# A change to a kernel

A Trainium2 kernel in raw Bass for eight cores. Each change is traced through the code before it is run; then its result is given, and at the end why.

## The inputs

From the reference program:

~~~python
D_MODEL = 1024
BATCH = 2
SEQ = 8192
DEPTH = 2
CHUNK = 64
N_MIXERS = 2
CONV_WIDTH = 3
N_HEADS = 16
HEAD_DIM = D_MODEL // N_HEADS
LEFT_CHUNKS = 8
BAND = (LEFT_CHUNKS + 1) * CHUNK
MAX_REL_DIST = 256
N_REL = 2 * MAX_REL_DIST + 1
D_FF = (((8 * D_MODEL + 2) // 3 + 255) // 256) * 256
N_CONV_LAYERS = (DEPTH + N_MIXERS - 1) // N_MIXERS
N_ATTN_LAYERS = DEPTH // N_MIXERS
N_ADA = 6
RMS_EPS = 1e-6
NEG_INF = -1e30
def setup_inputs(seed: int = 0) -> dict:
    key = jax.random.key(seed)
    ks = jax.random.split(key, 14)
    f32 = jnp.float32
    sd = D_MODEL ** -0.5
    x = jax.random.normal(ks[0], (BATCH, SEQ, D_MODEL), f32)
    c = jax.random.normal(ks[1], (BATCH, D_MODEL), f32)
    ada_w = jax.random.normal(ks[2], (DEPTH, D_MODEL, N_ADA * D_MODEL), f32) * (0.5 * sd)
    ada_b = jax.random.normal(ks[3], (DEPTH, N_ADA * D_MODEL), f32) * 0.02
    norm_gains = 1.0 + 0.02 * jax.random.normal(ks[4], (DEPTH, 4, D_MODEL), f32)
    conv_w_in = jax.random.normal(ks[5], (N_CONV_LAYERS, D_MODEL, 3 * D_MODEL), f32) * sd
    conv_w = jax.random.normal(ks[6], (N_CONV_LAYERS, CONV_WIDTH, D_MODEL), f32) * (CONV_WIDTH ** -0.5)
    conv_w_out = jax.random.normal(ks[7], (N_CONV_LAYERS, D_MODEL, D_MODEL), f32) * sd
    attn_w_qkv = jax.random.normal(ks[8], (N_ATTN_LAYERS, D_MODEL, 3 * D_MODEL), f32) * sd
    attn_rel_bias = jax.random.normal(ks[9], (N_ATTN_LAYERS, N_HEADS, N_REL), f32) * 0.1
    attn_w_out = jax.random.normal(ks[10], (N_ATTN_LAYERS, D_MODEL, D_MODEL), f32) * sd
    ffn_w_gate_up = jax.random.normal(ks[11], (DEPTH, D_MODEL, 2 * D_FF), f32) * sd
    ffn_w_down = jax.random.normal(ks[12], (DEPTH, D_FF, D_MODEL), f32) * (D_FF ** -0.5)
    return {"x": x, "c": c, "ada_w": ada_w, "ada_b": ada_b, "norm_gains": norm_gains,
            "conv_w_in": conv_w_in, "conv_w": conv_w, "conv_w_out": conv_w_out,
            "attn_w_qkv": attn_w_qkv, "attn_rel_bias": attn_rel_bias, "attn_w_out": attn_w_out,
            "ffn_w_gate_up": ffn_w_gate_up, "ffn_w_down": ffn_w_down}
~~~

## The kernel

This version passes the check below. Parts that the changes do not touch are left out, as marked.

~~~python
import ml_dtypes
import numpy as np
import concourse.bass as bass
import concourse.mybir as mybir
from concourse import bacc
from concourse.bass_utils import run_bass_kernel_spmd
F32 = mybir.dt.float32
BF16 = mybir.dt.bfloat16
AF = mybir.ActivationFunctionType
ALU = mybir.AluOpType
D = 1024
KC = 8
NT = 512
NB = 4
DFF = 2816
JC = 22
NH = 16
TOK_CORE = 2048
HALO = 512
EPS = 1e-6
NEG = -30000.0
N_TILES = 5
N_TOK = N_TILES * NT
# ... lines 24 to 29 stand in the diff
KINDS = ("conv", "ffn0", "attn", "ffn1")
ADA = [("ada", L, v, half) for L in range(2) for v in range(6) for half in range(2)]
FIRST = [("cin", fc) for fc in range(KC)] + [("cout", n) for n in range(2)]
FIRST += [("gu", 0, jp) for jp in range(JC // 2)] + [("down", 0, n, gi) for n in range(2) for gi in range(3)]
SECOND = [(x, n) for x in "kvq" for n in range(2)] + [("aout", n) for n in range(2)]
SECOND += [("gu", 1, jp) for jp in range(JC // 2)] + [("down", 1, n, gi) for n in range(2) for gi in range(3)]
UNITS = ADA + FIRST + SECOND
UNIT_AT = {name: i for i, name in enumerate(UNITS)}
SECOND_AT = {name: i for i, name in enumerate(SECOND)}
def shape_of(name):
    if name[0] == "down":
        return DOWN[name[3]][1], 512
    return KC, 384 if name[0] == "cin" else 512
def down_of(n, chunk, L):
    return ("down", L, n, chunk // 8)
def norm_items(st, blocks=range(NB)):
    return [[("sq", st, b)] for b in blocks], [[("xn", st, b)] for b in blocks]
def conv_items(t):
# ... lines 48 to 50 left out
    more = {fc: [] for fc in range(KC)}
    for b in range(NB):
        more[1 + b].append(("sq", nxt, b))
        more[2 + b].append(("xn", nxt, b))
    if t == 0:
        for half in range(2):
            more[2 + half].append(("ada", 0, 2, half))
    elif t <= 3:
        L, sub = ((0, 1), (1, 0), (1, 1))[t - 1]
        for i in range(6):
            more[i].append(("ada", L, 3 * sub + i // 2, i % 2))
    for fc in range(KC):
        o += [("cin", t, fc)] + more[fc]
    for b in range(NB):
        o += [("tr", nxt, b), ("m2", st, 0, b, 0, KC), ("m2", st, 1, b, 0, KC), ("post", st, b)]
    return o
def ffn0_items(t):
# ... lines 68 to 70 left out
    for j in range(JC):
        o += [("g", st, j), ("u", st, j)]
        if j >= 3 and (j - 3) % 4 == 0 and (j - 3) // 4 < NB:
            o.append(("sq", nxt, (j - 3) // 4))
        if j >= 5 and (j - 5) % 4 == 0 and (j - 5) // 4 < NB:
            o.append(("xn", nxt, (j - 5) // 4))
    for b in range(NB):
        o += [("tr", nxt, b), ("m2", st, 0, b, 0, JC), ("m2", st, 1, b, 0, JC), ("post", st, b)]
    return o
def ffn1_items(t):
    st = ("ffn1", t)
    first = []
    for j in range(JC):
        first += [("g", st, j), ("u", st, j)]
    second = []
    for n in range(2):
        for b in range(NB):
            second += [("m2", st, n, b, 0, 11), ("m2", st, n, b, 11, JC)]
            if n and b:
                second.append(("post", st, b - 1))
    return first, second + [("post", st, NB - 1)]
def heads_items(t, beside):
# ... lines 93 to 100 stand in the diff
        if 3 <= i < n + 3:
            o.append(("pv", t, i - 3))
            if (i - 3) % 8 == 7:
                o.append(("norm", t, (i - 3) // 8))
        if i >= 4 and (i - 4) % 8 == 7:
            o.append(("tc", t, (i - 4) // 8))
    return o
def kvq_items(t, which):
    o = []
    for x in which:
        if x == "v":
            o += [("v", t, b, n) for n in range(2) for b in range(NB)]
        else:
            o += [(x, t, fc) for fc in range(KC)]
    return o
def attn_items():
    o = kvq_items(0, "kv")
    o[8:8] = [(x, ("attn", 1), b) for b in range(NB) for x in ("sq", "xn")]
    o += [("tr", ("attn", 1), i) for i in range(4)]
    o += kvq_items(1, "kqv")
    for t in range(1, N_TILES):
# ... lines 122 to 124 left out
        if t + 1 < N_TILES:
            nxt = ("attn", t + 1)
            prenorm = [(x, nxt, b) for b in range(NB) for x in ("sq", "xn")]
# ... lines 128 to 132 left out
        for b in range(NB):
            o += [("m2", st, 0, b, 0, KC), ("m2", st, 1, b, 0, KC), ("post", st, b)]
        after = kvq_items(t + 1, "kqv") if t + 1 < N_TILES else []
        for i in range(max(len(after), len(tail))):
            o += after[i:i + 1] + tail[i:i + 1]
        o += [("tr", ff, i) for i in range(4)]
    first, second = ffn1_items(N_TILES - 1)
    return o + first + second
def order():
    st = ("conv", 0)
    o = [("sq", st, 0), ("sq", st, 1), ("xn", st, 0), ("sq", st, 2), ("xn", st, 1), ("sq", st, 3), ("xn", st, 2), ("xn", st, 3)]
    o += [("ada", 0, v, half) for v in range(2) for half in range(2)]
    o += [("pre",)] + [("tr", st, i) for i in range(4)]
    for t in range(N_TILES):
        o += conv_items(t)
# ... lines 148 to 153 stand in the diff
def units_of(item):
    kind = item[0]
    if kind == "ada":
        return [item]
    if kind == "cin":
        return [("cin", item[2])]
    if kind in ("g", "u"):
        return [("gu", LAYER_SUB[item[1][0]][0], item[2] // 2)]
    if kind in ("k", "q"):
        return [(kind, item[2] // 4)]
    if kind == "v":
        return [("v", item[3])]
    if kind == "m2":
        _, st, n, b, c0, c1 = item
# ... lines 168 to 171 left out
        return [("down", LAYER_SUB[st[0]][0], n, gi) for gi, (j0, nj) in enumerate(DOWN) if j0 < c1 and j0 + nj > c0]
# ... lines 173 to 175 left out
class Loads:
    def __init__(self):
        self.key = []
        self.first, self.last, self.slot, self.before = {}, {}, {}, {}
        for i, item in enumerate(ORDER):
            for name in units_of(item):
                key = (name, tile_of(item)) if name in SECOND_AT else (name, None)
                if key not in self.first:
                    self.first[key] = i
                    self.key.append(key)
# ... lines 186 to 188 left out
        for key in self.key:
# ... lines 190 to 206 left out
class Blocks:
    def __init__(self):
        self.key = []
        self.slot, self.before, self.free = {}, {}, {}
        for i, item in enumerate(ORDER):
            if item[0] == "sq" and item[1][0] != "ffn1":
                key = ("pre",) + item[1:]
                self.free[key] = AT[("xn",) + item[1:]]
            elif item[0] == "post":
                key = item
                self.free[key] = i
                if item[1][0] == "attn":
                    self.free[key] = AT[("xn", ("ffn1", item[1][1]), item[2])]
# ... lines 220 to 225 left out
            self.key.append(key)
# ... lines 227 to 231 left out
class Count:
    def __init__(self, name, sem, step, known):
        self.name, self.sem, self.step, self.known = name, sem, step, known
        self.value = 0
        self.after = {}
    def add(self, event):
        self.value += self.step
        self.after[event] = self.value
        return self.step
    def at(self, event):
        return 1 if self.known is None else self.known[self.name][event]
class Waits:
    def __init__(self, engine):
        self.engine = engine
        self.passed = {}
    def wait_ge(self, count, event):
        value = count.at(event)
        if self.passed.get(count.name, 0) < value:
            self.passed[count.name] = value
            self.engine.wait_ge(count.sem, value)
class Banks:
    def __init__(self):
        self.owner = [[] for _ in range(8)]
        self.bank = {}
        self.turn = {}
    def take(self, key, pool):
        i = self.turn.get(pool, 0)
        self.turn[pool] = (i + 1) % len(pool)
        bank = pool[i]
        self.bank[key] = bank
        before, self.owner[bank] = self.owner[bank], [key]
# ... lines 263 to 275 stand in the diff
        self.nc = bacc.Bacc("TRN2", target_bir_lowering=False)
        self.counts = {}
        self.banks = Banks()
        self.declare()
        self.signals()
    def count(self, name, step=1):
        c = Count(name, self.nc.alloc_semaphore(name), step, self.known)
        self.counts[name] = c
        return c
    def dram_in(self, name, shape, dt=F32):
        return self.nc.dram_tensor(name, list(shape), dt, kind="ExternalInput").ap()
    def dram(self, name, shape, dt=F32):
        return self.nc.dram_tensor(name, list(shape), dt, kind="Internal").ap()
    def sb(self, name, shape, dt, at=None):
        size = int(np.prod(shape[1:])) * (4 if dt == F32 else 2)
        if at is None:
            at, self.top = self.top, self.top + -(-size // 32) * 32
            assert self.top <= 229344, (name, self.top)
        return self.nc.alloc_sbuf_tensor_at(name, list(shape), dt, offset=at)
    def declare(self):
# ... lines 296 to 304 left out
        self.bias_t = self.dram_in("bias_t", [NH, 128, 640])
# ... lines 306 to 310 left out
        self.x2 = self.dram("x2", [N_TOK, D])
        self.x3 = self.dram("x3", [N_TOK, D])
        self.wbf = self.dram("wbf", [len(SECOND), 128, KC * 512], BF16)
        self.nbias = self.dram("nbias", [NH, 128, 640])
        self.grow = self.dram("grow", [4, D])
        sb = self.sb
        self.top = 16512
        w0 = self.top
        self.slots = [sb("slot%d" % i, [128, 4096 if i < 15 else 3072], BF16) for i in range(17)]
        at = w0 + 11 * 8192
        self.KT = sb("KT", [128, KC, 2, NT], BF16, at=at)
        self.V = sb("V", [128, 2, NB, D], BF16, at=at + 16384)
        self.QT = sb("QT", [128, KC, NT], BF16, at=at + 32768)
# ... lines 324 to 335 stand in the diff
        self.u = [sb("u%d" % i, [128, 514], F32, at=a0 + 10240 + 2080 * i) for i in range(2)]
        self.brow = sb("brow", [128, 512], F32, at=a0 + 14400)
        self.gnrow = sb("gnrow", [128, 512], F32, at=a0 + 16448)
        self.nb = sb("nb", [128, 640], F32, at=a0 + 18496)
        self.hT = sb("hT", [128, KC, NT], BF16)
        self.xn = sb("xn", [128, NB, D], BF16)
        self.x = sb("x", [128, NX, D], F32)
        self.junk = sb("junk", [128, 512], BF16)
        self.tres = sb("tres", [128, 2, 512], F32)
        self.th = sb("th", [128, 2, 512], F32)
        self.G0 = sb("G0", [128, D], F32)
        self.AB = sb("AB", [128, 2, 2, 2, KC], F32)
        self.col = sb("col", [128, 4], F32)
# ... lines 349 to 355 left out
        self.one = sb("one", [128, 8], F32)
# ... lines 357 to 360 left out
        self.vpre = sb("vpre", [128, 2], F32)
        self.hpre = sb("hpre", [128, KC, 2], BF16)
        self.ones2 = sb("ones2", [128, 128], BF16)
        self.mrow = sb("mrow", [128, 512], BF16)
        self.ps = nc.alloc_psum_tensor("ps", [128, 8, 512], F32)
    def signals(self):
        c = self.count
        self.consts = c("consts", 16)
        self.xpre_in = c("xpre_in", 16)
        self.x_in = [c("x_in%d" % s, 16) for s in range(NX)]
        self.x_out = [c("x_out%d" % s, 16) for s in range(NX)]
        self.w_cast = [c("w_cast%d" % s, 16) for s in range(17)]
        self.w_load = [c("w_load%d" % s, 16) for s in range(RING)]
# ... lines 374 to 380 stand in the diff
        self.G_in = [c("G_in%d" % i, 16) for i in range(2)]
        self.mm = c("mm")
        self.c_tanh = c("c_tanh")
        self.sq_done = c("sq_done")
        self.xn_done = c("xn_done")
        self.hT_done = c("hT_done")
        self.row_copied = c("row_copied")
        self.v_copied = c("v_copied")
        self.t1_done = c("t1_done")
        self.vpre_done = c("vpre_done")
        self.h_sq = c("h_sq")
        self.tanh_done = c("tanh_done")
        self.kq_done = c("kq_done")
# ... lines 394 to 408 left out
        self.z_done = c("z_done")
        self.PT_done = c("PT_done")
        self.sum_inv = c("sum_inv")
        self.norm_done = c("norm_done")
        self.set_done = c("set_done")
        self.ms_done = c("ms_done")
        self.rstd_done = c("rstd_done")
        self.hrstd_done = c("hrstd_done")
        self.nb_done = c("nb_done")
    def st(self, c0, n=1):
        return self.stats[:, c0:c0 + n]
    def pre_col(self, st, b):
        return 8 * KINDS.index(st[0]) + b
    def post_col(self, st, b):
# ... lines 423 to 431 stand in the diff
    def key_of(self, name, item):
        return (name, tile_of(item)) if name in SECOND_AT else (name, None)
    def drained(self, key):
        kind = key[0]
        if kind == "tr":
            return [(self.hT_done, (key[1], 2 * key[2] + 1))]
        if kind == "pre":
            return [(self.hpre_done, KC - 1)]
        if kind == "ada":
            return [(self.gate_done, key)] if key[2] % 3 == 2 else [(self.row_copied, key)]
        if kind == "turn":
            return [(self.col_done if key[1][2] % 3 else self.ab_done, key[1])]
        if kind == "c":
            return [((self.act_done, ("conv", key[1], key[2])), (self.u_done, (key[1], key[2])), (self.v_copied, (key[1], key[2])))[key[3]]]
        if kind == "cp":
            return [(self.carry_done, ("pre", key[1]))]
        if kind == "m2":
            return [(self.tres_done, key[1:])]
        if kind == "g":
            return [(self.s_done, key[1:])]
        if kind == "u":
            return [(self.act_done, key[1:])]
        if kind in ("k", "q"):
            return [(self.kq_done, key)]
# ... lines 456 to 462 stand in the diff
            return [(self.ctx_done, key[1:])]
        return [(self.norm_done, key[1:])]
    def pe_program(self):
        e, w = self.nc.tensor, Waits(self.nc.tensor)
        ps, mm, banks = self.ps, self.mm, self.banks
        def after(keys):
            for key in keys:
                for count, event in self.drained(key):
                    w.wait_ge(count, event)
        def bank_of(key, pool):
            bank, before = banks.take(key, pool)
            after(before)
# ... lines 475 to 483 left out
        def ada(item, main):
# ... lines 485 to 487 left out
            W = unit(item, item)
            bank = bank_of(item, main)
            for kc in range(KC):
                ins = e.matmul(ps[0:1, bank, :], lhsT=self.c_bf[:, kc:kc + 1], rhs=W[:, kc, :], start=(kc == 0), stop=(kc == KC - 1))
            ins.then_inc(mm.sem, mm.add(item))
# ... lines 493 to 497 left out
            for c in range(4):
                ins = e.matmul(ps[:, bank, c:c + 1], lhsT=self.brow[0:1, c * 128:(c + 1) * 128], rhs=self.one[0:1, 0:1], start=True, stop=True)
            ins.then_inc(mm.sem, mm.add(("turn", item)))
        def pre(item):
            w.wait_ge(self.xn_done, "pre")
            bank = bank_of(item, TURN0)
            for kc in range(KC):
                ins = e.transpose(out=self.psb(bank)[:, kc * 128:(kc + 1) * 128], in_=self.act[:, kc // 4, kc % 4 * 128:kc % 4 * 128 + 128],
                                  identity=self.ident[:])
            ins.then_inc(mm.sem, mm.add(item))
        def tr(item, turn):
            _, st, i = item
            w.wait_ge(self.xn_done, (st, NB - 1))
            bank = bank_of(item, turn)
            for kk in range(2):
                kc = 2 * i + kk
                for b in range(NB):
                    ins = e.transpose(out=self.psb(bank)[:, kk * 512 + b * 128:kk * 512 + (b + 1) * 128], in_=self.xn[:, b, kc * 128:(kc + 1) * 128],
                                      identity=self.ident[:])
            ins.then_inc(mm.sem, mm.add(item))
        def hT_mm(key, W, c0, main):
            bank = bank_of(key, main)
            for kc in range(KC):
                ins = e.matmul(ps[:, bank, :], lhsT=W[:, kc, c0:c0 + 128], rhs=self.hT[:, kc, :], start=(kc == 0), stop=(kc == KC - 1))
            ins.then_inc(mm.sem, mm.add(key))
        def cin(item, main):
            _, t, fc = item
            w.wait_ge(self.hT_done, (("conv", t), KC - 1))
            W = unit(("cin", fc), item)
            for g in (2, 1, 0):
                hT_mm(("c", t, fc, g), W, g * 128, main)
            if t == 0:
                w.wait_ge(self.hpre_done, KC - 1)
                bank = bank_of(("cp", fc), main)
                for i, g in enumerate((1, 2)):
                    for kc in range(KC):
                        ins = e.matmul(ps[:, bank, 2 * i:2 * i + 2], lhsT=W[:, kc, g * 128:(g + 1) * 128], rhs=self.hpre[:, kc, :],
                                       start=(kc == 0), stop=(kc == KC - 1))
                ins.then_inc(mm.sem, mm.add(("cp", fc)))
        def m2(item, main):
            _, st, n, b, c0, c1 = item
            last = KC if st[0] in ("conv", "attn") else JC
            key = ("m2", st, n, b)
            bank = bank_of(key, main) if c0 == 0 else banks.bank[key]
            for name in units_of(item):
                W = unit(name, item)
                j0, nj = DOWN[name[3]] if name[0] == "down" else (0, KC)
                for j in range(max(c0, j0), min(c1, j0 + nj)):
# ... lines 546 to 552 left out
                    ins = e.matmul(ps[:, bank, :], lhsT=lhsT, rhs=W[:, j - j0, :], start=(j == 0), stop=(j == last - 1))
            ins.then_inc(mm.sem, mm.add(key if c1 == last else item))
        def gu(item, main):
            kind, st, j = item
            w.wait_ge(self.hT_done, (st, KC - 1))
            W = unit(("gu", LAYER_SUB[st[0]][0], j // 2), item)
            hT_mm(item, W, (j % 2) * 128 + (256 if kind == "u" else 0), main)
        def kq(item, main):
            kind, t, fc = item
            w.wait_ge(self.hT_done, (("attn", t), KC - 1))
            W = unit((kind, fc // 4), item)
            hT_mm(item, W, (fc % 4) * 128, main)
        def v(item, main):
            _, t, b, n = item
            w.wait_ge(self.hT_done, (("attn", t), KC - 1))
            W = unit(("v", n), item)
            bank = bank_of(item, main)
            for kc in range(KC):
# ... lines 571 to 593 stand in the diff
            w.wait_ge(self.exp_done, (t, i))
            bank = bank_of(item, TURN1)
            for j in range(5):
                ins = e.transpose(out=self.psb(bank)[:, j * 128:(j + 1) * 128], in_=self.P[:, i % 3, j * 128:(j + 1) * 128], identity=self.ident[:])
# ... lines 598 to 604 stand in the diff
                w.wait_ge(self.v_done, (t, NB - 1, 1))
            w.wait_ge(self.PT_done, (t, i))
            c0 = (2 * qb + h % 2) * 64
            for j in range(5):
                kb = qb + j
                rhs = self.V[:, (t - 1) % 2 if kb < NB else t % 2, kb % NB, h * 64:(h + 1) * 64]
                ins = e.matmul(ps[:, PV1[0], c0:c0 + 64], lhsT=self.PT[:, i % 2, j * 128:(j + 1) * 128], rhs=rhs, start=(j == 0), stop=(j == 4))
            ins.then_inc(mm.sem, mm.add(item))
        def turn_ctx(item):
            _, t, hp = item
            w.wait_ge(self.norm_done, (t, hp))
            bank = bank_of(item, TURN1)
            for qb in range(NB):
                ins = e.transpose(out=self.psb(bank)[:, qb * 128:(qb + 1) * 128], in_=self.pair[:, hp % 2, qb * 128:(qb + 1) * 128], identity=self.ident[:])
            ins.then_inc(mm.sem, mm.add(item))
        w.wait_ge(self.consts, "all")
        second = False
        for item in ORDER:
            kind = item[0]
            second = second or kind == "k"
            main, turn = (MAIN1, TURN1) if second else (MAIN0, TURN0)
# ... lines 626 to 641 left out
            elif kind == "S":
                scores(item)
# ... lines 644 to 649 left out
    def act_program(self):
        e, w = self.nc.scalar, Waits(self.nc.scalar)
        ps, mm, bank = self.ps, self.mm, self.banks.bank
        def sq(item):
# ... lines 654 to 662 left out
            e.activation(out=self.xn[:, b, :], in_=self.x[:, s, :], func=AF.Square, scale=1.0 / 32, accum_out=self.st(self.pre_col(st, b))).then_inc(
                self.sq_done.sem, self.sq_done.add((st, b)))
        def xn(item):
            _, st, b = item
            w.wait_ge(self.rstd_done, (st, b))
            e.activation(out=self.xn[:, b, :], in_=self.x[:, BLOCKS.of("pre", st, b), :], func=AF.Copy, scale=self.st(self.pre_col(st, b) + 4)).then_inc(
                self.xn_done.sem, self.xn_done.add((st, b)))
        def pre():
            w.wait_ge(self.xpre_in, "x")
            e.activation(out=self.act[:, 0:2, :], in_=self.tres[:], func=AF.Square, scale=1.0 / 32, accum_out=self.st(152)).then_inc(
                self.sq_done.sem, self.sq_done.add("pre"))
            w.wait_ge(self.rstd_done, "pre")
            e.activation(out=self.act[:, 0:2, :], in_=self.tres[:], func=AF.Copy, scale=self.st(153)).then_inc(
                self.xn_done.sem, self.xn_done.add("pre"))
        def tr(item):
# ... lines 678 to 685 left out
            for kk in range(2):
                kc = 2 * i + kk
                e.activation(out=self.hT[:, kc, :], in_=self.psb(bank[item])[:, kk * 512:(kk + 1) * 512], func=AF.Identity,
                             scale=self.AB[:, L, sub, 0, kc:kc + 1], bias=self.AB[:, L, sub, 1, kc:kc + 1]).then_inc(
                    self.hT_done.sem, self.hT_done.add((st, kc)))
        def ada(item):
# ... lines 692 to 696 left out
            e.copy(out=self.brow[0:1, :], in_=ps[0:1, bank[item], :]).then_inc(self.row_copied.sem, self.row_copied.add(item))
        def cin(item):
# ... lines 699 to 702 left out
            e.copy(out=self.vcopy[:], in_=ps[:, bank[("c", t, fc, 2)], :]).then_inc(self.v_copied.sem, self.v_copied.add((t, fc)))
            if t == 0:
# ... lines 705 to 707 left out
                e.copy(out=self.vpre[:], in_=ps[:, bank[("cp", fc)], 2:4]).then_inc(self.vpre_done.sem, self.vpre_done.add(fc))
# ... lines 709 to 711 left out
            e.activation(out=self.th[:, 0, :], in_=self.u[fc % 2][:, 2:514], func=AF.Copy, scale=self.cw[:, fc, 2:3]).then_inc(
                self.t1_done.sem, self.t1_done.add((t, fc)))
        def m2(item):
            _, st, n, b, c0, c1 = item
            if c1 != (KC if st[0] in ("conv", "attn") else JC):
# ... lines 717 to 722 left out
            e.activation(out=self.junk[:], in_=ps[:, bank[key], :], func=AF.Square, scale=1.0 / 32,
                         accum_out=self.st(self.post_col(st, b) + 4 * n)).then_inc(self.h_sq.sem, self.h_sq.add(key[1:]))
        def gate(item):
            _, st, j = item
            w.wait_ge(mm, item)
            if j >= 2:
                w.wait_ge(self.act_done, (st, j - 2))
            elif st[1] > (0 if st[0] == "ffn0" else 1):
                w.wait_ge(self.act_done, ((st[0], st[1] - 1), JC - 2 + j))
            e.activation(out=self.th[:, j % 2, :], in_=ps[:, bank[item], :], func=AF.Tanh, scale=0.5).then_inc(
                self.tanh_done.sem, self.tanh_done.add((st, j)))
        def kq(item):
            kind, t, fc = item
            w.wait_ge(mm, item)
            if kind == "k":
                ins = e.copy(out=self.KT[:, fc, t % 2, :], in_=ps[:, bank[item], :])
            else:
                ins = e.activation(out=self.QT[:, fc, :], in_=ps[:, bank[item], :], func=AF.Copy, scale=-0.125)
# ... lines 741 to 747 stand in the diff
            e.activation(out=self.P[:, i % 3, :], in_=self.z[:, i % 2, :], func=AF.Exp, bias=self.st(96 + i % 3), scale=-1.0,
                         accum_out=self.st(104 + 8 * (h // 2 % 2) + 2 * qb + h % 2)).then_inc(self.exp_done.sem, self.exp_done.add((t, i)))
        def ctx(item):
            _, t, hp = item
            w.wait_ge(mm, item)
            e.copy(out=self.ctxT[:, hp, :], in_=self.psb(bank[item])[:, 0:512]).then_inc(self.ctx_done.sem, self.ctx_done.add((t, hp)))
        junk = [None]
        tr_before, hT_before, row_before = {}, {}, {}
        turned, taken, row = None, None, None
        for item in ORDER:
            if item[0] == "sq" and item[2] == 0 and turned:
                tr_before[item[1]] = turned
            if item[0] == "tr":
# ... lines 761 to 772 left out
        e.activation(out=self.c_th[:], in_=self.c_sb[:], func=AF.Tanh, scale=0.5).then_inc(self.c_tanh.sem, self.c_tanh.add("c"))
        for item in ORDER:
# ... lines 775 to 777 left out
            elif kind == "xn":
                xn(item)
            elif kind == "pre":
                pre()
            elif kind == "tr":
                tr(item)
            elif kind == "ada":
                ada(item)
            elif kind == "cin":
                cin(item)
            elif kind == "m2":
                m2(item)
            elif kind == "g":
# ... lines 791 to 797 stand in the diff
    def dve_program(self):
        e, w = self.nc.vector, Waits(self.nc.vector)
        ps, mm, bank = self.ps, self.mm, self.banks.bank
        def pre(item):
            w.wait_ge(mm, item)
            w.wait_ge(self.ab_done, ("ada", 0, 0, 1))
            w.wait_ge(self.ab_done, ("ada", 0, 1, 1))
            for kc in range(KC):
                e.tensor_scalar(out=self.hpre[:, kc, :], in0=self.psb(bank[item])[:, kc * 128:kc * 128 + 2], scalar1=self.AB[:, 0, 0, 0, kc:kc + 1],
                                scalar2=self.AB[:, 0, 0, 1, kc:kc + 1], op0=ALU.mult, op1=ALU.add).then_inc(self.hpre_done.sem, self.hpre_done.add(kc))
        def ada(item):
            _, L, v, half = item
            sub = v // 3
            if v % 3 == 2:
# ... lines 812 to 814 left out
                e.tensor_tensor(out=self.brow[0:1, :], in0=ps[0:1, bank[item], :], in1=self.brow[0:1, :], op=ALU.add).then_inc(
# ... lines 816 to 821 left out
            src = ps[:, bank[("turn", item)], 0:4]
# ... lines 823 to 834 left out
        def cin(item):
            _, t, fc = item
            u = self.u[fc % 2]
            if t == 0:
                w.wait_ge(self.vpre_done, fc)
                e.scalar_tensor_tensor(out=self.carry[:, fc, :], in0=ps[:, bank[("cp", fc)], 0:2], scalar=self.cmask_sb[:, 0:1],
# ... lines 841 to 857 left out
            e.tensor_tensor(out=u[:, 2:514], in0=ps[:, bank[("c", t, fc, 1)], :], in1=self.vcopy[:], op=ALU.mult).then_inc(
# ... lines 859 to 870 left out
            if t and fc == 0:
                w.wait_ge(mm, ("m2", ("conv", t - 1), 1, NB - 1))
            e.tensor_tensor(out=self.act[:, fc, :], in0=ps[:, bank[("c", t, fc, 0)], :], in1=t1, op=ALU.mult).then_inc(
                self.act_done.sem, self.act_done.add(("conv", t, fc)))
        def up(item):
# ... lines 876 to 878 left out
            e.scalar_tensor_tensor(out=th, in0=th, scalar=1.0, in1=ps[:, bank[("g", st, j)], :], op0=ALU.add, op1=ALU.mult).then_inc(
# ... lines 880 to 885 left out
            e.scalar_tensor_tensor(out=self.act[:, j, :], in0=th, scalar=0.5, in1=ps[:, bank[item], :], op0=ALU.mult, op1=ALU.mult).then_inc(
# ... lines 887 to 891 left out
        def part(st, n, b):
            if st[0] == "ffn1":
                return self.tres[:, b % 2, :] if n else self.tres0[:, b, :]
            return self.tres[:, n, :]
        def m2(item):
            _, st, n, b, c0, c1 = item
            if c1 != (KC if st[0] in ("conv", "attn") else JC):
# ... lines 899 to 908 left out
            e.tensor_tensor(out=part(st, n, b), in0=ps[:, bank[key], :], in1=gate_rows(st)[:, n * 512:(n + 1) * 512], op=ALU.mult).then_inc(
                self.tres_done.sem, self.tres_done.add((st, n, b)))
        def post(item):
            _, st, b = item
            c, s = self.post_col(st, b), BLOCKS.of("post", st, b)
            w.wait_ge(self.hrstd_done, (st, b, 1))
            w.wait_ge(self.tres_done, (st, 1, b))
            w.wait_ge(self.x_in[s], item)
            for n in range(2):
                half = self.x[:, s, n * 512:(n + 1) * 512]
                e.scalar_tensor_tensor(out=half, in0=part(st, n, b), scalar=self.st(c + 12), in1=half, op0=ALU.mult, op1=ALU.add).then_inc(
                    self.x_new.sem, self.x_new.add((st, b, n)))
            posted[0] = (st, b)
        def v(item):
            _, t, b, n = item
            w.wait_ge(mm, item)
# ... lines 925 to 937 stand in the diff
            w.wait_ge(mm, item)
            if i >= 2:
                w.wait_ge(mm, ("pv", t, i - 2))
            e.tensor_copy(out=self.PT[:, i % 2, :], in_=self.psb(bank[item])[:, 0:640]).then_inc(self.PT_done.sem, self.PT_done.add((t, i)))
        def norm(item):
            _, t, hp = item
            c = 104 + 8 * (hp % 2)
            w.wait_ge(self.exp_done, (t, 8 * hp + 7))
            e.reciprocal(out=self.st(c + 16, 8), in_=self.st(c, 8)).then_inc(self.sum_inv.sem, self.sum_inv.add((t, hp)))
            w.wait_ge(self.sum_inv, (t, hp))
            w.wait_ge(mm, ("pv", t, 8 * hp + 7))
            if hp >= 2:
                w.wait_ge(mm, ("tc", t, hp - 2))
            e.tensor_tensor(out=self.pair[:, hp % 2, :].rearrange("p (h d) -> p h d", d=64), in0=ps[:, PV1[0], :].rearrange("p (h d) -> p h d", d=64),
# ... lines 952 to 956 left out
        for item in ORDER:
# ... lines 958 to 969 left out
        for item in ORDER:
            kind = item[0]
            if kind == "pre":
                pre(item)
            elif kind == "ada":
                ada(item)
            elif kind == "cin":
                cin(item)
            elif kind == "u":
                up(item)
            elif kind == "m2":
                m2(item)
            elif kind == "post":
# ... lines 983 to 989 stand in the diff
            elif kind == "norm":
                norm(item)
    def freed(self, w, key):
        before = LOADS.before[key]
        if before is None:
            return
        item = ORDER[LOADS.last[before]]
        if item[0] == "cin":
            item = ("cp", item[2]) if item[1] == 0 else ("c", item[1], item[2], 0)
        elif item[0] == "m2" and item[5] == (KC if item[1][0] in ("conv", "attn") else JC):
            item = item[:4]
        w.wait_ge(self.mm, item)
    def pool_program(self):
# ... lines 1003 to 1038 left out
        e.memset(self.one[:], 1.0).then_inc(self.set_done.sem, self.set_done.add("one"))
        e.memset(self.half[:], -0.5).then_inc(self.set_done.sem, self.set_done.add("half"))
        e.memset(self.tres[:], 0.0).then_inc(self.set_done.sem, self.set_done.add("tres"))
        e.memset(self.ones2[:], 1.0).then_inc(self.set_done.sem, self.set_done.add("ones2"))
        w.wait_ge(self.set_done, "half")
        work = []
        for n, key in enumerate(LOADS.key):
            if key[1] is None:
                before = LOADS.before[key]
                work.append((LOADS.last[before] if before else -1, 4, n, cast, key))
        for h in range(NH):
            work.append((AT[("cin", 1 + h // 4, 2 * (h % 4) + 1)], 3, h, negate, h))
        for i in range(len(SECOND)):
            work.append((AT[("g", ("ffn0", i // 6), 3 + 3 * (i % 6))], 3, i, second, i))
        for n, item in enumerate(ORDER):
            if item[0] == "sq":
                work.append((n, 1, n, rstd, item))
            elif item[0] == "pre":
                work.append((n, 1, n, rstd_pre, item))
            elif item[0] == "post":
                work.append((n, 2, n, rstd_post, item))
        for _, _, _, run, key in sorted(work, key=lambda x: x[:3]):
            run(key)
    def sp_program(self):
# ... lines 1063 to 1070 left out
        def rows_of(kind, st, b):
            r = st[1] * NT + b * 128
# ... lines 1073 to 1078 left out
            return self.x3[r:r + 128, :], self.out[r - NT:r - NT + 128, :]
# ... lines 1080 to 1090 left out
                made = ("post", (SOURCE[st[0]], st[1]), b)
                w.wait_ge(self.x_out[BLOCKS.slot[made]], made)
            e.dma_start(out=self.x[:, s, :], in_=rows_of(*key)[0]).then_inc(self.x_in[s].sem, self.x_in[s].add(key))
        def store_x(key):
            _, st, b = key
            s = BLOCKS.slot[key]
            w.wait_ge(self.x_new, (st, b, 1))
            e.dma_start(out=rows_of(*key)[1], in_=self.x[:, s, :]).then_inc(self.x_out[s].sem, self.x_out[s].add(key))
        def load_nb(h):
            if h:
                w.wait_ge(self.nb_out, h - 1)
            e.dma_start(out=self.nb[:], in_=self.bias_t[h]).then_inc(self.nb_in.sem, self.nb_in.add(h))
        def store_nb(h):
# ... lines 1104 to 1116 stand in the diff
            c0 = v * D + half * 512
            before = AT_ADA[item]
            if before:
                if before[2] % 3 == 2:
                    w.wait_ge(self.grow_out, before)
                else:
                    w.wait_ge(self.mm, ("turn", before))
            e.dma_start(out=self.brow[0:1, :], in_=self.ada_b[L:L + 1, c0:c0 + 512]).then_inc(self.brow_in.sem, self.brow_in.add(item))
            e.dma_start(out=self.gnrow[0:1, :], in_=self.gains[L, 2 * (v // 3) + 1:2 * (v // 3) + 2, half * 512:half * 512 + 512]).then_inc(
                self.gnrow_in.sem, self.gnrow_in.add(item))
        def rows_out(item):
            _, L, v, half = item
            w.wait_ge(self.gate_done, item + ("out",))
            g = 2 * L + v // 3
            e.dma_start(out=self.grow[g:g + 1, half * 512:half * 512 + 512], in_=self.brow[0:1, :]).then_inc(self.grow_out.sem, self.grow_out.add(item))
        def load_G(kind):
            g = KINDS.index(kind)
            w.wait_ge(self.grow_out, ("ada", g // 2, 3 * (g % 2) + 2, 1))
            if kind == "ffn0":
                w.wait_ge(self.tres_done, (("conv", N_TILES - 1), 1, NB - 1))
            elif kind == "attn":
                w.wait_ge(self.tres_done, (("ffn0", N_TILES - 1), 1, NB - 1))
            elif kind == "ffn1":
                w.wait_ge(self.mm, ("m2", ("ffn0", N_TILES - 1), 1, NB - 1))
# ... lines 1141 to 1144 left out
        before = None
        for item in ORDER:
# ... lines 1147 to 1149 left out
        for out, src in ((self.c_sb[:], self.cvec), (self.ident[:], self.idbf), (self.cmask_sb[:], self.cmask), (self.cw[:], self.conv_wT),
                         (self.bT[:], self.ada_bT), (self.gT[:], self.gainsT), (self.mrow[0:1, :], self.hmask[0:1, :]),
                         (self.mrow[64:65, :], self.hmask[1:2, :])):
# ... lines 1153 to 1157 left out
        for n, key in enumerate(LOADS.key):
            if key[1] is not None:
                work.append((LOADS.last[LOADS.before[key]], 3, n, load_w, (key,)))
        for n, key in enumerate(BLOCKS.key):
            before = BLOCKS.before[key]
            i = BLOCKS.free[before] + 3 if before else -1
            if key[1][0] in SOURCE:
                i = max(i, AT[("post", (SOURCE[key[1][0]], key[1][1]), key[2])] + 4)
            work.append((i, 2, n, load_x, (key,)))
            if key[0] == "post":
                work.append((AT[key], 1, n, store_x, (key,)))
        for h in range(NH):
            i = AT[("cin", 1 + h // 4, 2 * (h % 4))]
# ... lines 1171 to 1177 stand in the diff
                work.append((AT[AT_ADA[item]], 6, n, rows_in, (item,)))
                work.append((AT[item], 6, n, rows_out, (item,)))
        work.append((AT[("ada", 0, 2, 1)], 7, 0, load_G, ("conv",)))
        work.append((AT[("m2", ("conv", N_TILES - 1), 1, NB - 1, 0, KC)], 7, 0, load_G, ("ffn0",)))
        work.append((AT[("m2", ("ffn0", N_TILES - 1), 1, NB - 1, 0, JC)], 7, 0, load_G, ("attn",)))
        work.append((AT[("m2", ("ffn0", N_TILES - 1), 1, NB - 1, 0, JC)], 7, 1, load_G, ("ffn1",)))
        for _, _, _, run, args in sorted(work, key=lambda x: x[:3]):
            run(*args)
        for s in range(NX):
            last = [key for key in BLOCKS.key if key[0] == "post" and BLOCKS.slot[key] == s][-1]
            w.wait_ge(self.x_out[s], last)
    def build(self):
        with self.nc.Block() as block:
# ... lines 1191 to 1216 left out
def _weight_units(ada_w, conv_w_in, conv_w_out, attn_w_qkv, attn_w_out, ffn_w_gate_up, ffn_w_down):
# ... lines 1218 to 1222 left out
    for name in UNITS:
        kind = name[0]
        if kind == "ada":
            c0 = name[2] * D + name[3] * 512
            put(name, ada_w[name[1]][:, c0:c0 + 512])
# ... lines 1228 to 1239 left out
        else:
            c0 = "qkv".index(kind) * D + name[1] * 512
            put(name, attn_w_qkv[0][:, c0:c0 + 512])
# ... lines 1243 to 1269 left out
def _rows(xb, lo, hi):
    out = np.zeros((hi - lo, xb.shape[1]), dtype=np.float32)
    a = max(lo, 0)
    if hi > a:
        out[a - lo:] = xb[a:hi]
    return out
def kernel(x, c, ada_w, ada_b, norm_gains, conv_w_in, conv_w, conv_w_out, attn_w_qkv, attn_rel_bias, attn_w_out,
# ... lines 1277 to 1284 left out
    for k in range(n_cores):
# ... lines 1286 to 1288 left out
        in_maps.append(m)
# ... lines 1290 to 1295 left out
~~~

## The check

Each version is built for the chip and then run in the instruction-level simulator with its race detector on. The run must end, and the outputs must be finite and agree with the reference within bounds. A version can fail by a data race, a semaphore race, a deadlock, NaN or inf, wrong values, a read of memory that it has not written, or a refusal by the build. The simulator fills memory that was never written with NaN and refuses most reads of bytes that still belong to an earlier tile.

## Change 1, to the kernel above

~~~diff
--- before.py
+++ after.py
@@ -24,6 +24,7 @@
 N_OUT = (N_TILES - 1) * NT
 NX = 5
 RING = 6
+NBIAS = 4
 DOWN = ((0, 8), (8, 8), (16, 6))
 LAYER_SUB = {"conv": (0, 0), "ffn0": (0, 1), "attn": (1, 0), "ffn1": (1, 1)}
 SOURCE = {"ffn0": "conv", "attn": "ffn0", "ffn1": "attn"}
@@ -93,8 +94,10 @@
     o = []
     n = 64
     for i in range(n + 5):
+        if i < n and i % 2 == 0:
+            o.append(("S", t, i))
         if i < n:
-            o.append(("S", t, i))
+            o.append(("soft", t, i))
         o += beside[len(beside) * i // n:len(beside) * (i + 1) // n]
         if 2 <= i < n + 2:
             o.append(("T", t, i - 2))
@@ -148,6 +151,10 @@
     for t in range(N_TILES):
         o += ffn0_items(t)
     return o + attn_items()
+def step_of(i):
+    return 2 * (i // 8) + i % 2, i % 8 // 2
+def last_step(h):
+    return 8 * (h // 2) + 6 + h % 2
 ORDER = order()
 AT = {item: i for i, item in enumerate(ORDER)}
 assert len(AT) == len(ORDER)
@@ -263,13 +270,14 @@
         return bank, before
     def take_scores(self, key):
         _, t, i = key
-        bank = MAIN1[0] if t == 1 and i % 2 else 0
+        bank = MAIN1[0] if t == 1 and i % 4 else 0
+        before = [k for b in range(bank, bank + 3) for k in self.owner[b]]
+        for b in range(bank, bank + 3):
+            self.owner[b] = [key]
         self.bank[key] = bank
-        before = [k for b in (bank, bank + 1) for k in self.owner[b]]
-        self.owner[bank] = self.owner[bank + 1] = [key]
         return before
 TURN0, MAIN0 = (0, 1), (2, 3, 4, 5, 6, 7)
-TURN1, PV1, MAIN1 = (2,), (3,), (4, 5, 6, 7)
+TURN1, PV1, MAIN1 = (3,), (4,), (5, 6, 7)
 class Program:
     def __init__(self, known):
         self.known = known
@@ -324,12 +332,13 @@
         self.G1 = sb("G1", [128, D], F32, at=at + 40960)
         at = w0 + 6 * 8192
         self.ctxT = sb("ctxT", [128, KC, NT], BF16, at=at)
-        self.bias = sb("bias", [128, 3, 640], F32, at=at + 8192)
-        self.P = sb("P", [128, 3, 640], BF16, at=at + 8192 + 7680)
-        self.PT = sb("PT", [128, 2, 640], BF16, at=at + 8192 + 7680 + 3840)
-        self.z = sb("z", [128, 2, 640], F32, at=at + 8192 + 7680 + 3840 + 2560)
-        self.pair = sb("pair", [128, 2, 512], BF16, at=at + 8192 + 7680 + 3840 + 2560 + 5120)
-        self.tres0 = sb("tres0", [128, NB, 512], F32, at=at + 8192 + 7680 + 3840 + 2560 + 5120 + 2048)
+        self.bias = sb("bias", [128, NBIAS, 640], F32, at=at + 8192)
+        at += 8192 + NBIAS * 2560
+        self.P = sb("P", [128, 3, 640], BF16, at=at)
+        self.PT = sb("PT", [128, 2, 640], BF16, at=at + 3840)
+        self.z = sb("z", [128, 2, 640], F32, at=at + 3840 + 2560)
+        self.pair = sb("pair", [128, 2, 512], BF16, at=at + 3840 + 2560 + 5120)
+        self.tres0 = sb("tres0", [128, NB, 512], F32, at=at + 3840 + 2560 + 5120 + 2048)
         a0 = self.top
         self.act = sb("act", [128, JC, NT], BF16)
         self.vcopy = sb("vcopy", [128, 512], F32, at=a0 + 8192)
@@ -374,7 +383,7 @@
         self.w_bf = [c("w_bf%d" % i, 16) for i in range(len(SECOND))]
         self.nb_in = c("nb_in", 16)
         self.nb_out = c("nb_out", 16)
-        self.bias_in = [c("bias_in%d" % i, 16) for i in range(3)]
+        self.bias_in = [c("bias_in%d" % i, 16) for i in range(NBIAS)]
         self.brow_in = c("brow_in", 16)
         self.gnrow_in = c("gnrow_in", 16)
         self.grow_out = c("grow_out", 16)
@@ -423,9 +432,9 @@
         return 32 + 16 * KINDS.index(st[0]) + b
     def psb(self, bank):
         return self.ps[:, bank, :].bitcast(BF16)
-    def scores(self, key):
-        bank = self.banks.bank[key]
-        return self.ps[:, bank:bank + 2, :].rearrange("p a b -> p (a b)")[:, 0:640]
+    def scores(self, t, i):
+        bank = self.banks.bank[("S", t, i - i % 2)]
+        return self.ps[:, bank:bank + 3, :].rearrange("p a b -> p (a b)")[:, i % 2 * 640:i % 2 * 640 + 640]
     def weights(self, name, s):
         nk, width = shape_of(name)
         return self.slots[s][:, 0:nk * width].rearrange("p (k c) -> p k c", c=width)
@@ -456,7 +465,7 @@
         if kind == "v":
             return [(self.v_done, key[1:])]
         if kind == "S":
-            return [(self.z_done, key[1:])]
+            return [(self.z_done, (key[1], key[2] + 1))]
         if kind == "T":
             return [(self.PT_done, key[1:])]
         if kind == "tc":
@@ -571,23 +580,28 @@
                 ins = e.matmul(ps[:, bank, :], lhsT=self.hT[:, kc, b * 128:(b + 1) * 128], rhs=W[:, kc, :], start=(kc == 0), stop=(kc == KC - 1))
             ins.then_inc(mm.sem, mm.add(item))
         def scores(item):
-            _, t, i = item
-            h, qb = i // 4, i % 4
-            fc, r0, q0 = h // 2, (h % 2) * 64, qb * 128
+            _, t, i0 = item
             after(banks.take_scores(item))
-            out = self.scores(item)
-            if i == 0:
+            if i0 == 0:
                 w.wait_ge(self.kq_done, ("q", t, KC - 1))
-            qT = self.QT[r0:r0 + 64, fc, q0:q0 + 128]
-            edges = sorted({0, NT - q0, 512, 640})
-            for lo, hi in zip(edges[:-1], edges[1:]):
-                old = lo < NT - q0
-                k0 = q0 + lo if old else lo - (NT - q0)
-                rhs = self.KT[r0:r0 + 64, fc, (t - 1) % 2 if old else t % 2, k0:k0 + hi - lo]
-                masked = old and t == 1
-                ins = e.matmul(out[:, lo:hi], lhsT=qT, rhs=rhs, start=True, stop=not masked)
-                if masked:
-                    ins = e.matmul(out[:, lo:hi], lhsT=self.ones2[r0:r0 + 1, :], rhs=self.mrow[r0:r0 + 1, 0:hi - lo], start=False, stop=True)
+            qb = step_of(i0)[1]
+            q0 = qb * 128
+            for h2, c0, c1 in ((0, 512, 640), (1, 384, 640), (0, 0, 512), (1, 0, 384)):
+                fc, r0 = i0 // 8, h2 * 64
+                out = self.scores(t, i0 + h2)
+                if (h2, c0) == (1, 0):
+                    w.wait_ge(mm, item + ("shared",))
+                edges = sorted({c0, c1} | {x for x in (NT - q0, 512) if c0 < x < c1 and (x == NT - q0 or q0 == 0)})
+                for lo, hi in zip(edges[:-1], edges[1:]):
+                    old = lo < NT - q0
+                    k0 = q0 + lo if old else lo - (NT - q0)
+                    rhs = self.KT[r0:r0 + 64, fc, (t - 1) % 2 if old else t % 2, k0:k0 + hi - lo]
+                    masked = old and t == 1
+                    ins = e.matmul(out[:, lo:hi], lhsT=self.QT[r0:r0 + 64, fc, q0:q0 + 128], rhs=rhs, start=True, stop=not masked)
+                    if masked:
+                        ins = e.matmul(out[:, lo:hi], lhsT=self.ones2[r0:r0 + 1, :], rhs=self.mrow[r0:r0 + 1, 0:hi - lo], start=False, stop=True)
+                if (h2, c0) == (0, 512):
+                    ins.then_inc(mm.sem, mm.add(item + ("shared",)))
             ins.then_inc(mm.sem, mm.add(item))
         def turn_p(item):
             _, t, i = item
@@ -598,7 +612,7 @@
             ins.then_inc(mm.sem, mm.add(item))
         def values(item):
             _, t, i = item
-            h, qb = i // 4, i % 4
+            h, qb = step_of(i)
             if i % 8 == 0:
                 bank_of(("pv", t, i // 8), PV1)
             if i == 0:
@@ -741,7 +755,7 @@
             ins.then_inc(self.kq_done.sem, self.kq_done.add(item))
         def exp(item):
             _, t, i = item
-            h, qb = i // 4, i % 4
+            h, qb = step_of(i)
             if i >= 3:
                 w.wait_ge(mm, ("T", t, i - 3))
             w.wait_ge(self.z_done, (t, i))
@@ -791,7 +805,7 @@
                 gate(item)
             elif kind in ("k", "q"):
                 kq(item)
-            elif kind == "S":
+            elif kind == "soft":
                 exp(item)
             elif kind == "tc":
                 ctx(item)
@@ -925,13 +939,15 @@
             e.tensor_copy(out=self.V[:, t % 2, b, n * 512:(n + 1) * 512], in_=ps[:, bank[item], :]).then_inc(self.v_done.sem, self.v_done.add((t, b, n)))
         def top(item):
             _, t, i = item
-            w.wait_ge(mm, item)
-            w.wait_ge(self.bias_in[(t * NH + i // 4) % 3], (t, i // 4))
+            h, qb = step_of(i)
+            s = (t * NH + h) % NBIAS
+            w.wait_ge(mm, ("S", t, i - i % 2))
+            w.wait_ge(self.bias_in[s], (t, h))
             if i >= 2:
                 w.wait_ge(self.exp_done, (t, i - 2))
             elif t > 1:
                 w.wait_ge(self.exp_done, (t - 1, 62 + i))
-            e.tensor_tensor_reduce(out=self.z[:, i % 2, :], in0=self.scores(item), in1=self.bias[:, (t * NH + i // 4) % 3, :], scale=1.0, scalar=3.0e38,
+            e.tensor_tensor_reduce(out=self.z[:, i % 2, :], in0=self.scores(t, i), in1=self.bias[:, s, :], scale=1.0, scalar=3.0e38,
                                    op0=ALU.add, op1=ALU.min, accum_out=self.st(96 + i % 3)).then_inc(self.z_done.sem, self.z_done.add((t, i)))
         def copy_pT(item):
             _, t, i = item
@@ -983,7 +999,7 @@
                 post(item)
             elif kind == "v":
                 v(item)
-            elif kind == "S":
+            elif kind == "soft":
                 top(item)
             elif kind == "T":
                 copy_pT(item)
@@ -1104,13 +1120,13 @@
             w.wait_ge(self.nb_done, h)
             e.dma_start(out=self.nbias[h], in_=self.nb[:]).then_inc(self.nb_out.sem, self.nb_out.add(h))
         def load_bias(t, h):
-            if (t, h) < (1, 3):
+            if (t, h) < (1, NBIAS):
                 w.wait_ge(self.mm, ("u", ("ffn0", N_TILES - 1), JC - 1))
                 w.wait_ge(self.nb_out, NH - 1)
             else:
-                before = (t, h - 3) if h >= 3 else (t - 1, NH - 3 + h)
-                w.wait_ge(self.z_done, (before[0], 4 * before[1] + 3))
-            s = (t * NH + h) % 3
+                before = (t, h - NBIAS) if h >= NBIAS else (t - 1, NH - NBIAS + h)
+                w.wait_ge(self.z_done, (before[0], last_step(before[1])))
+            s = (t * NH + h) % NBIAS
             e.dma_start(out=self.bias[:, s, :], in_=self.nbias[h]).then_inc(self.bias_in[s].sem, self.bias_in[s].add((t, h)))
         def rows_in(item):
             _, L, v, half = item
@@ -1171,7 +1187,10 @@
             work.append((i, 4, h, load_nb, (h,)))
             work.append((AT[("cin", 1 + h // 4, 2 * (h % 4) + 1)] + 1, 4, h, store_nb, (h,)))
             for t in range(1, N_TILES):
-                i = AT[("S", t, 4 * h - 9)] if h >= 3 else AT[("S", t - 1, 55 + 4 * h)] if t > 1 else AT[("k", 0, 0)]
+                if h >= NBIAS:
+                    i = AT[("soft", t, last_step(h - NBIAS))]
+                else:
+                    i = AT[("soft", t - 1, last_step(NH - NBIAS + h))] if t > 1 else AT[("k", 0, 0)]
                 work.append((i, 5, NH * t + h, load_bias, (t, h)))
         for n, item in enumerate(AT_ADA):
             if item[2] % 3 == 2:
~~~

### Trace

1. Hunks in order.
- Constant `NBIAS = 4`.
- `heads_items`: `S` only at even i, new item `soft` at every i.
- `step_of`, `last_step`: step to (head, query block), and the last step of a head.
- `take_scores`: three banks from 0 or `MAIN1[0]`; `TURN1` is bank 3, `PV1` bank 4, `MAIN1` banks 5, 6, 7.
- SBUF overlay: `bias` has four slots; P, PT, z, pair and tres0 move up.
- `bias_in`: four semaphores.
- `scores(t, i)`: a 640-column half of a three-bank region; `drained("S")` becomes z_done of step i+1.
- PE `scores`: two heads per item, four column groups, a "shared" increment and wait on mm.
- `values`, `exp`, `top`: head and block by `step_of`; ACT and DVE dispatch on `soft`.
- `load_bias` and its place in the SP list.

2. Step mapping. i=0 gives (0,0), 1 gives (1,0), 2 gives (0,1), 7 gives (1,3), 8 gives (2,0), 63 gives (15,3). In `exp` the accumulator column is `104 + 8 * (h // 2 % 2) + 2 * qb + h % 2`, which is 104 + 8·(i//8 % 2) + i%8. A head pair's eight sums thus come from steps 8hp to 8hp+7, as `norm` waits with `exp_done, (t, 8 * hp + 7)`. The value column `(2 * qb + h % 2) * 64` is (i%8)·64. `pair` then holds, per block, two heads of 64, and `turn_ctx` takes 128 columns per qb into ctxT[:, hp]. Layout agrees.

3. Score geometry. Half 0 is columns 0–639, half 1 is 640–1279 of 1536. Groups: (0,512,640) is bank 1 columns 0–127; (1,384,640) starts at column 1024, bank 2 columns 0–255; (0,0,512) is bank 0; (1,0,384) is bank 1 columns 128–511. No matmul crosses a bank.
Keys: at qb=0, half 1 splits at 512: old keys 384–511, new keys 0–127. At qb=1, NT−q0=384: (0,512,640) reads new 128–255, (1,384,640) new 0–255, (0,0,512) splits at 384, (1,0,384) reads old 128–511. At qb=2 the edge is 256: (1,0,384) gives old 256–511 and new 0–127, and (0,512,640) new 256–383. At qb=3 the edge is 128: (0,512,640) reads new 384–511, (1,384,640) new 256–511, (0,0,512) old 384–511 and new 0–383. All 640 columns of both halves are written from the right keys.

4. Do two row tiles meet in one bank? Heads use rows 0–63 and 64–127, and the Trainium skill (PSUM) says writes from different row tiles into one bank at once collide. Bank 1 is written by half 0 first and half 1 last. Between them stands `w.wait_ge(mm, item + ("shared",))`, whose increment sits on the last matmul of (0,0,512), issued after (0,512,640). The TensorE page states that matmuls complete in program order, so that increment covers the bank 1 write. (1,384,640) goes to bank 2 beside banks 0 and 1. The wait follows its increment in PE's stream, so it cannot block itself. Closed.

5. Accumulation flags. (1,0,384) starts with `start=True` in bank 1 and clears bits there, but half 0 has finished any masked pair (start then add) by then; each edge range is a complete group before the next begins. Cleared bits leave data in place. Closed.

6. PSUM reuse. `top` waits for `("S", t, i - i % 2)`, whose increment is on the last matmul of the item, so both halves are complete. For t>1 every S takes banks 0–2 and waits z_done of (t, i+1) of the earlier pair, the last DVE read; z_done is produced in DVE order, so step i is covered. Earlier owners of banks 0–2 are collected over all three owner lists. The new banks 3 and 4 go through `take`, which also returns the old owner.

7. Can this later drain deadlock? PE at step i issues S(i), beside items, T(i-2), pv(i-3); at i+1 beside, T(i-1), pv(i-2); then S(i+2) waits z_done(i+1). DVE reaches top(i+1) after top(i), copy of T(i-2) and possibly norm; these need PE work of steps up to i. top(i+1) needs exp(i-1), which needs T(i-4). No cycle.
A narrower suspicion: at t=1 with i%4=2 the scores own banks 5–7, and a beside matmul between soft(i) and soft(i+1) would wait for z_done(i+1), which DVE would reach only after that beside item. Does t=1 have beside matmuls? The lines that build `beside` are left out. The printed ones point to none: `gate` takes tile 1 as the first ffn1 tile, and the output row is `r - NT`, so no ffn1 tile 0 exists to run beside t=1; `prenorm` holds only sq and xn, which use no bank in PE; `after` comes later. For t>1 the scores never own 5–7. Closed as far as printed.

8. Three main banks in place of four. g(j), u(j), g(j+1) take 5, 6, 7; u(j+1) takes 5 and waits s_done(j), made by DVE at item u(j), before u(j+1). An m2 in two parts keeps its bank, as nothing issued between its parts takes a main bank. No cycle.

9. SBUF overlay from slot 6. ctxT 0–8192, bias to 18432, P to 22272, PT to 24832, z to 29952, pair to 32000, tres0 to 40192; KT starts at 40960. No overlap.

10. Bias now runs from slot 7 into slot 8. Might slot 8 still hold a `down` unit when the first load arrives? The first `load_bias` calls wait only for the last u of ffn0 and for `nb_out`, and the slot assignment is left out. However, the load stands on SP at `AT[("k", 0, 0)]`. Earlier in SP's sorted list is `store_x` for ("post", ("ffn0", 4), 3), which waits x_new, made after tres_done of the last ffn0 m2. Thus SP has already waited for the last read of every ffn0 unit, whatever the slot. P, PT, z, pair and tres0 are written by ACT or DVE after later PE results. Closed.

11. Bias ring. Slot is h%4. Head 4 at t waits z_done(t, last_step(0)=6); head 5 step 7; head 0 at t+1 waits step 54 (head 12), head 3 step 63. last_step is each head's last read. Head 4 is needed at step 16, and its SP entry is at soft(6): early enough. Each slot has its own semaphore, and its next load follows the consumption of the former, so no two loads share a count in flight.

12. Dispatch and side buffers. PE's chain handles S only; ACT and DVE handle soft. z[i%2] waits exp(i-2); P[i%3] waits T(i-3). At a new tile S(t,0) follows T(t-1,63) on PE, which waited exp 63, and top(t,0) waits that S, covering stat column 96. mm keeps 64 score increments per tile, 32 pairs times two.

13. The riskiest access is half 1's write to shared bank 1, closed by the wait on "shared". The residual doubt is the unseen beside list at t=1. No fault is met; the forecast is a pass.

Verdict before the run: it passes the check (chance of passing: 88 in 100).

### Result

The version passed the check. It also gave the right result on a Trainium2 chip.

## Why change 1 passed

A near version failed with a data race:

~~~text
PsumBankConflict: PSUM bank conflict (core 0): PE WRITE(ps) and the earlier PE WRITE(ps) both use PSUM bank 1, partitions 0-31, and nothing orders them: the earlier instruction is PE instruction #5019 and engine PE is only synchronized with PE instructions through #4992. PSUM collision: two Tensor Engine matmuls from different row tiles (stationary operands at SBUF partitions 64 and 0, tiling mode 64x128) write the same PSUM bank quadrant (partitions 0-127 and 0-127) without ordering. The PE array runs different row tiles of one tiling mode concurrently; on trn2 this is NRT error 1004 (PSUM_COLLISION) at 4 or more fp32 columns per matmul and silently wrong sums at 1-2 columns.
[cut]
~~~

From that version to this one (the hunks that bear on the fault; 6 others are left out):

~~~diff
--- before.py
+++ after.py
@@ -583,20 +585,22 @@
             if i0 == 0:
                 w.wait_ge(self.kq_done, ("q", t, KC - 1))
-            parts = []
-            for i in (i0, i0 + 1):
-                h, qb = step_of(i)
-                q0 = qb * 128
-                edges = sorted({0, NT - q0, 384 if h % 2 else 512, 512 if q0 == 0 else 640, 640})
-                parts += [(lo, h, q0, hi) for lo, hi in zip(edges[:-1], edges[1:])]
-            for lo, h, q0, hi in sorted(parts):
-                fc, r0 = h // 2, (h % 2) * 64
-                out = self.scores(t, i0 + h % 2)
-                old = lo < NT - q0
-                k0 = q0 + lo if old else lo - (NT - q0)
-                rhs = self.KT[r0:r0 + 64, fc, (t - 1) % 2 if old else t % 2, k0:k0 + hi - lo]
-                masked = old and t == 1
-                ins = e.matmul(out[:, lo:hi], lhsT=self.QT[r0:r0 + 64, fc, q0:q0 + 128], rhs=rhs, start=True, stop=not masked)
-                if masked:
-                    ins = e.matmul(out[:, lo:hi], lhsT=self.ones2[r0:r0 + 1, :], rhs=self.mrow[r0:r0 + 1, 0:hi - lo], start=False, stop=True)
+            qb = step_of(i0)[1]
+            q0 = qb * 128
+            for h2, c0, c1 in ((0, 512, 640), (1, 384, 640), (0, 0, 512), (1, 0, 384)):
+                fc, r0 = i0 // 8, h2 * 64
+                out = self.scores(t, i0 + h2)
+                if (h2, c0) == (1, 0):
+                    w.wait_ge(mm, item + ("shared",))
+                edges = sorted({c0, c1} | {x for x in (NT - q0, 512) if c0 < x < c1 and (x == NT - q0 or q0 == 0)})
+                for lo, hi in zip(edges[:-1], edges[1:]):
+                    old = lo < NT - q0
+                    k0 = q0 + lo if old else lo - (NT - q0)
+                    rhs = self.KT[r0:r0 + 64, fc, (t - 1) % 2 if old else t % 2, k0:k0 + hi - lo]
+                    masked = old and t == 1
+                    ins = e.matmul(out[:, lo:hi], lhsT=self.QT[r0:r0 + 64, fc, q0:q0 + 128], rhs=rhs, start=True, stop=not masked)
+                    if masked:
+                        ins = e.matmul(out[:, lo:hi], lhsT=self.ones2[r0:r0 + 1, :], rhs=self.mrow[r0:r0 + 1, 0:hi - lo], start=False, stop=True)
+                if (h2, c0) == (0, 512):
+                    ins.then_inc(mm.sem, mm.add(item + ("shared",)))
             ins.then_inc(mm.sem, mm.add(item))
         def turn_p(item):
~~~

The easiest place to break is PSUM bank 1. Each score item now lays two heads side by side in three banks, so columns 512 to 639 of the first head and columns 0 to 383 of the second share the middle bank. The heads use stationary rows 0–63 and 64–127, which are two row tiles. The Trainium skill's PSUM page gives the rule, and the message repeats it: different row tiles may not write one bank and quadrant at the same time, and software must order them.

Here `w.wait_ge(mm, item + ("shared",))` stands before the `(1, 0)` group. Its increment is added where `(h2, c0) == (0, 512)`, that is on the matmul of `(0, 512, 640)`, the first head's only write to bank 1. An increment attached to a matmul fires when it completes, so that write is done by then. `(1, 384, 640)`, issued in between, goes to bank 2.

The near version sorted the parts by column and issued both heads with no wait among them. Its message names bank 1, operands at partitions 64 and 0, and PE synchronized with itself only through #4992 when #5019 mattered. Likely the pair is a second-head write at partition 64 followed by a first-head write at 512 and up; the message does not print the columns.

The trace in hindsight. The forecast was right. Step 4 decided it: it found the shared bank, the two row tiles and the wait with its increment, and the near version's message confirms that this was the real risk. Step 3's column counts and bank split recount correctly, and so do step 9's byte ends and step 11's ring steps. One statement in step 4 is false: the increment does not sit on `(0, 0, 512)`. The test `(h2, c0) == (0, 512)` compares `c0`, so it picks `(0, 512, 640)`; the wait then covers the bank 1 write directly, and the step's conclusion stands. Step 7 rested on the left-out lines that build `beside`, and step 10 on the unseen slot assignment, answered by SP's order. The pass settles that neither deadlocks nor races in the simulator; the run on a chip gave the right result too.

To carry over. When a change packs matmul outputs from stationary operands at different row positions, in one tiling mode, into one PSUM bank and quadrant, check that a wait or an explicit drain on the tensor queue covers the first row tile's write to that bank before the second row tile writes it.
